# A change to a kernel

A Trainium2 kernel in raw Bass. Each change is traced through the code before it is run; then its result is given, and at the end why.

## The inputs

From the reference program:

~~~python
D_MODEL = 1024
BATCH = 1
SEQ = 512
DEPTH = 2
DEC_BATCH = 1
DEC_SEQ = 32
PAST_LEN = 1024
CHUNK = 64
N_EVEN = (DEPTH + 1) // 2
N_ODD = DEPTH // 2
EPS = 1e-6
A_CHUNK = 128
A_WIDTH = D_MODEL // 2
A_HEADS = 4
A_GROUP = A_WIDTH // A_HEADS
B_HEAD_DIM = 64
B_Q_HEADS = (D_MODEL // 2) // B_HEAD_DIM
B_KV_HEADS = 2
B_GROUPS = B_Q_HEADS // B_KV_HEADS
B_WINDOW = 128
B_WIN_CHUNKS = B_WINDOW // CHUNK
B_QW = B_Q_HEADS * B_HEAD_DIM
B_KW = B_KV_HEADS * B_HEAD_DIM
ROPE_DIMS = B_HEAD_DIM // 4
ROPE_THETA = 500000.0
AB_IN = 2 * A_WIDTH + B_QW + 2 * B_KW
AB_OUT = A_WIDTH + B_QW
C_WINDOWS = (2, 4, 8, 16)
C_GROUPS = len(C_WINDOWS)
C_GROUP = D_MODEL // C_GROUPS
C_HIST = max(C_WINDOWS) - 1
D_FF = -(-8 * D_MODEL // (3 * 256)) * 256
kernel_name = 'hybrid_streaming_encoder_step'
_drawn_inputs = setup_inputs
def setup_inputs(seed: int = 0) -> dict:
    key = jax.random.key(seed)
    ks = jax.random.split(key, 18)
    f32 = jnp.float32
    nrm = lambda k, shape, s: jax.random.normal(k, shape, f32) * s
    return {
        'x_prompt': nrm(ks[0], (BATCH, SEQ, D_MODEL), 1.0),
        'x_sample': nrm(ks[1], (DEC_BATCH, DEC_SEQ, D_MODEL), 1.0),
        'cache_b_k': nrm(ks[2], (N_EVEN, DEC_BATCH, B_WINDOW, B_KV_HEADS, B_HEAD_DIM), 1.0),
        'cache_b_v': nrm(ks[3], (N_EVEN, DEC_BATCH, B_WINDOW, B_KV_HEADS, B_HEAD_DIM), 1.0),
        'state_c_pool': nrm(ks[4], (N_ODD, DEC_BATCH, C_HIST, D_MODEL), 1.0),
        'norm_g': 1.0 + nrm(ks[5], (DEPTH, 4, D_MODEL), 0.05),
        'ab_w_in': nrm(ks[6], (N_EVEN, D_MODEL, AB_IN), D_MODEL ** -0.5),
        'a_ln_g': 1.0 + nrm(ks[7], (N_EVEN, A_WIDTH), 0.05),
        'a_ln_b': nrm(ks[8], (N_EVEN, A_WIDTH), 0.02),
        'a_ws': nrm(ks[9], (N_EVEN, A_HEADS, A_CHUNK, A_CHUNK), A_CHUNK ** -0.5),
        'a_bs': 1.0 + nrm(ks[10], (N_EVEN, A_HEADS, A_CHUNK), 0.05),
        'b_sinks': nrm(ks[11], (N_EVEN, B_Q_HEADS), 0.5),
        'ab_w_out': nrm(ks[12], (N_EVEN, AB_OUT, D_MODEL), AB_OUT ** -0.5),
        'c_w': nrm(ks[13], (N_ODD, C_GROUPS, C_GROUP, C_GROUP), C_GROUP ** -0.5),
        'c_scale': 1.0 + nrm(ks[14], (N_ODD, D_MODEL), 0.05),
        'ffn_w_in': nrm(ks[15], (DEPTH, D_MODEL, 2 * D_FF), D_MODEL ** -0.5),
        'ffn_w_out': nrm(ks[16], (DEPTH, D_FF, D_MODEL), D_FF ** -0.5),
    }
def setup_inputs(seed=0):
    import zlib
    import numpy as np
    out = dict(_drawn_inputs(seed))
    spreads = {}
    factors = {'a_ln_b': 2.956, 'b_sinks': 8.0}
    for name, (base, spread) in spreads.items():
        noise = np.random.default_rng([zlib.crc32(name.encode()), seed]).standard_normal(out[name].shape)
        drawn = base * np.exp(spread * noise) if base else spread * noise
        out[name] = __import__('jax').numpy.asarray(drawn.astype(out[name].dtype))
    for name, factor in factors.items():
        out[name] = (out[name] * factor).astype(out[name].dtype)
    return out
~~~

## The kernel

This version passes the check below. Parts that the changes do not touch are left out, as marked.

~~~python
from contextlib import ExitStack
import concourse.bass as bass
import numpy as np
from concourse import mybir
F32 = mybir.dt.float32
F32R = mybir.dt.float32r
ACT = mybir.ActivationFunctionType
ALU = mybir.AluOpType
AX = mybir.AxisListType
P = 128
D = 1024
KC = D // P
SEQ, DEC, PAST = 512, 32, 1024
TOK = SEQ + DEC
CUT = 2 * P
DFF = 2816
FC = DFF // P
CHUNK = 64
NCH = SEQ // CHUNK
HD = 64
AW = 512
AH = 4
NQ, NKV = 8, 2
ROPE, THETA = 16, 500000.0
# ... lines 25 to 29 left out
SCALE = HD ** -0.5
TILES = [(t * P, P) for t in range(SEQ // P)] + [(SEQ, DEC)]
NT = len(TILES)
# ... lines 33 to 37 left out
GATE_BANKS = (0, 2, 4, 0)
FIRST_BANKS = ((5, 6), (3, 4), (5, 6), (3, 4), (5, 6))
FIRST_BLOCKS = (*((t, j) for t in range(3) for j in range(2)), *((t, 2) for t in range(3)), *((3, j) for j in range(3)),
                *((t, 3) for t in range(4)), *((4, j) for j in range(4)))
TURN_BEFORE = {(1, 0): 2, (0, 2): 3, (0, 3): 4}
# ... lines 43 to 49 stand in the diff
CARRY = 16
C_AFTER = ((15, 16), (22, 24))
STAGE = {
    (0, 1): {"sum": 1, "spread": 3, "scale": (3, 5, 7, 9), "fold": 11, "pre": 13, "again": 15, "x": (15, 17, 19, 21)},
    (1, 0): {"sum": 0, "spread": 1, "scale": (1, 2, 3, 4), "fold": 6, "pre": 8, "rows": (7, 7, 8, 8),
             "keep": (9, 9, 10, 10), "bands": (11, 11, 12, 12, 13, 13, 14, 14)},
    (2, 0): {"sum": 20, "spread": 21, "scale": (21, 22, 23, 24), "fold": 26, "pre": 28, "again": 29,
             "x": (29, 30, 31, 32)},
    (1, 1): {"sum": 2, "spread": 4, "scale": (4, 5, 7, 8), "fold": 10, "pre": 12, "rows": (10, 11, 11, 15, 15, 16),
# ... lines 59 to 66 stand in the diff
    seq = [("in", j) for j in range(14)] + [("out", u) for u in range(len(OUT_DEPTHS))]
    for layer in range(2):
        for b in range(2):
            for u in range(2 * FC):
# ... lines 71 to 77 stand in the diff
                    seq.append(("c", 0, C_AFTER[0].index(n)))
    return seq
UNITS = unit_sequence()
AT = {unit: m for m, unit in enumerate(UNITS)}
U_IN, U_OUT = AT["in", 0], AT["out", 0]
GU_PASS = {(layer, b): range(AT["gu", layer, b, 0], AT["gu", layer, b, 2 * FC - 1] + 1)
# ... lines 84 to 89 stand in the diff
    return KC * s + d + 1
def add_count(s, d):
    return (KC - 1) * s + d
# ... lines 93 to 100 stand in the diff
    if UNITS[m][0] == "fo":
        a, b = PIECES[UNITS[m][3] % 4]
        return (b - a) * P
    return UNIT
def out_order(e):
    return [step for step, (_, b) in enumerate(OUT_STEPS) if b in (None, OUT_STEPS[e][1])].index(e)
# ... lines 107 to 112 left out
def stepper(chain):
    due = [next(chain, None)]
    def run(slot):
        while due[0] is not None and due[0] <= slot:
            due[0] = next(chain, None)
    return run
LAST, LATER = 1 << 20, 0.5
# ... lines 120 to 130 left out
def pooling_matrices():
# ... lines 132 to 134 left out
    for w in POOLS:
# ... lines 136 to 139 left out
        rows = np.zeros((P, DEC))
# ... lines 141 to 144 left out
def build(nc, x_prompt, x_sample, cache_k, cache_v, state, norm_g, ab_w_in, ln_g, ln_b, a_ws, a_bs, b_sinks,
          ab_w_out, c_w, c_scale, ffn_w_in, ffn_w_out, constants,
          y_p, y_s, bk_p, bv_p, cp_p, bk_s, bv_s, cp_s, av_s):
    with ExitStack() as ctx:
        def sb(name, shape, dt=F32, scope=ctx):
            return scope.enter_context(nc.sbuf_tensor(name, shape, dt))
        def sem(name):
            return ctx.enter_context(nc.semaphore(name))
        ps = ctx.enter_context(nc.psum_tensor("ps", [P, 8 * 512], F32))
        def flat(b, c0, n, p=P):
            return ps[0:p, b * 512 + c0:b * 512 + c0 + n]
# ... lines 156 to 159 left out
        def width(b):
            return TOK - CUT if b else CUT
        def frames(b):
            return slice(CUT, TOK) if b else slice(0, CUT)
# ... lines 164 to 169 left out
        whi = sb("whi", [P, NSPLIT, UNIT], F32R)
        wlo = sb("wlo", [P, NSPLIT, UNIT], F32R)
# ... lines 172 to 175 left out
        tmp2 = sb("tmp2", [P, 2, TOK])
        ident = sb("ident", [P, P])
# ... lines 178 to 185 left out
        rs = sb("rs", [P, 6])
# ... lines 187 to 189 left out
        def gain(layer, j, k):
            c = (layer * 4 + j) * KC + k
            return gains[:, c:c + 1]
# ... lines 193 to 233 left out
        with ExitStack() as inner_a:
            half_a = [sb(name, [P, FC, CUT], F32R, inner_a) for name in ("mhi_a", "mlo_a")]
            with ExitStack() as inner_b:
                half_b = [sb(name, [P, FC, TOK - CUT], F32R, inner_b) for name in ("mhi_b", "mlo_b")]
            with ExitStack() as pool_b:
                rows_b = sb("rows_b", [P, 3, D], F32, pool_b)
                z_b = sb("z_b", [P, KC, TOK - CUT], F32, pool_b)
                band_later = sb("band_later", [P, 4, P + CARRY], F32, pool_b)
                band_sample = sb("band_sample", [P, 4, DEC], F32, pool_b)
                gain_row = sb("gain_row", [P, D], F32, pool_b)
# ... lines 244 to 256 stand in the diff
        x_loaded = [sem(f"x_loaded{i}") for i in range(NT)]
        ident_loaded, gains_loaded, rope_loaded = sem("ident_loaded"), sem("gains_loaded"), sem("rope_loaded")
        ws_loaded, bs_loaded, ln_loaded = sem("ws_loaded"), sem("bs_loaded"), sem("ln_loaded")
        sinks_loaded, kc_loaded, vc_loaded = sem("sinks_loaded"), sem("kc_loaded"), sem("vc_loaded")
        hist_loaded, band_loaded = sem("hist_loaded"), sem("band_loaded")
        set_up, set_sample, set_stats, set_gaps = sem("set_up"), sem("set_sample"), sem("set_stats"), sem("set_gaps")
        gains_turned, gains_ready = sem("gains_turned"), sem("gains_ready")
        first_turned, x_squared = sem("first_turned"), sem("x_squared")
        first_scaled, first_kept = sem("first_scaled"), sem("first_kept")
        first_hi, first_lo, va_done = sem("first_hi"), sem("first_lo"), sem("va_done")
        ws_turned, wm_ready, kc_turned, kc_ready = sem("ws_turned"), sem("wm_ready"), sem("kc_turned"), sem("kc_ready")
        first_rms, first_rstd = sem("first_rms"), sem("first_rstd")
        first_spread, first_r_ready = sem("first_spread"), sem("first_r_ready")
        def sems(name, n=2):
            return [sem(f"{name}{i}") for i in range(n)]
        z_out, z_added, sq_summed, rooted = sems("z_out"), sems("z_added"), sems("sq_summed"), sems("rooted")
        rstd_done, rstd_spread, r_kept = sems("rstd_done"), sems("rstd_spread"), sems("r_kept")
        z_scaled, h_added, h_squared, sq_added = sems("z_scaled"), sems("h_added"), sems("h_squared"), sems("sq_added")
        x_scaled, x_hi_done, x_lo_done = sems("x_scaled"), sems("x_hi_done"), sems("x_lo_done")
        guarded, c_gain_ready = sem("guarded"), sem("c_gain_ready")
        x_hi, x_lo = sem("x_hi"), sem("x_lo")
        va_gelu, va_stats, va_bn, ln_rms_ready = sem("va_gelu"), sem("va_stats"), sem("va_bn"), sem("ln_rms_ready")
        ln_rstd_ready, va_normed, va_scaled, va_ready = sem("ln_rstd_ready"), sem("va_normed"), sem("va_scaled"), sem("va_ready")
        v_evacuated, rope_swapped, rope_sined, rope_cosined = sem("v_evacuated"), sem("rope_swapped"), sem("rope_sined"), sem("rope_cosined")
        rope_done, k_s_ready, k_turned, k_out_ready = sem("rope_done"), sem("k_s_ready"), sem("k_turned"), sem("k_out_ready")
        gate_done, gate_biased, sinks_ready = sem("gate_done"), sem("gate_biased"), sem("sinks_ready")
        scored, s_masked, topped, peaked = sem("scored"), sem("s_masked"), sem("topped"), sem("peaked")
        shifted, sink_shifted, exp_done, summed = sem("shifted"), sem("sink_shifted"), sem("exp_done"), sem("summed")
        den_ready, rden_ready, p_ready = sem("den_ready"), sem("rden_ready"), sem("p_ready")
        p_turned, p_t_ready, pv_done, att_hi, att_lo = sem("p_turned"), sem("p_t_ready"), sem("pv_done"), sem("att_hi"), sem("att_lo")
        u_evacuated, u_half_out, u_half_done, u_gelu, ya_ready, ya_hi, ya_lo = sem("u_evacuated"), sem("u_half_out"), sem("u_half_done"), sem("u_gelu"), sem("ya_ready"), sem("ya_hi"), sem("ya_lo")
        ya_last, v_copied, v_turned, v_ready, rope_scaled = sem("ya_last"), sem("v_copied"), sem("v_turned"), sem("v_ready"), sem("rope_scaled")
        silu_done, up_mult, m_hi, m_lo = sem("silu_done"), sem("up_mult"), sem("m_hi"), sem("m_lo")
        out_half_done = sem("out_half_done")
# ... lines 291 to 297 stand in the diff
        def first_x(t, i):
            return (tmp, tmp2)[t % 2][:, i, 0:4 * P].rearrange("p (k n) -> p k n", k=4)[:, :, 0:TILES[t][1]]
        def first_cols(x, t, i):
            return x[:, 4 * i:4 * i + 4, TILES[t][0]:TILES[t][0] + TILES[t][1]]
        block = ctx.enter_context(nc.Block())
        @block.sync
        def _(sp):
            rows = ab_w_in[0].rearrange("(k p) n -> p k n", p=P)
            out_rows = ab_w_out[0]
            def raw_free(m):
                if m >= NRAW:
                    sp.wait_ge(w_lo, m - NRAW + 1)
            def tiles(m, n=UNIT):
                return raw[:, m % NRAW, 0:n]
            def load_x(t):
                t0, n = TILES[t]
                src = x_prompt[0, t0:t0 + n, :] if t0 < SEQ else x_sample[0]
                sp.dma_start(x_tok[0:n, t, :], src).then_inc(x_loaded[t], 16)
# ... lines 316 to 329 left out
            sp.dma_start(ws[:, :, :], a_ws[0].rearrange("h i j -> i h j")).then_inc(ws_loaded, 16)
            sp.dma_start(k_cache[:, :], cache_k[0, 0, WIN - CHUNK:WIN].rearrange("t g d -> t (g d)")).then_inc(kc_loaded, 16)
            sp.dma_start(v_s[CHUNK:P, :], cache_v[0, 0, WIN - CHUNK:WIN].rearrange("t g d -> t (g d)")).then_inc(vc_loaded, 16)
# ... lines 333 to 357 left out
            for u, d in enumerate(OUT_DEPTHS):
                m = U_OUT + u
                raw_free(m)
                dst = tiles(m).rearrange("p (k n) -> p k n", k=KC)
                cols = slice(d * P, (d + 1) * P)
# ... lines 363 to 369 left out
            def load(m):
                unit = UNITS[m]
                if unit[0] == "gu":
                    _, layer, _, u = unit
                    col = (u // 2) * P + (u % 2) * DFF
                    src = ffn_w_in[layer].rearrange("(k p) n -> p k n", p=P)[:, :, col:col + P]
                    dst = tiles(m).rearrange("p (k n) -> p k n", k=KC)
                elif unit[0] == "fo":
# ... lines 378 to 380 left out
                    src = ffn_w_out[layer].rearrange("(c p) n -> p c n", p=P)[:, a:b, d * P:(d + 1) * P]
                    dst = tiles(m, (b - a) * P).rearrange("p (c n) -> p c n", n=P)
                else:
                    j = unit[2]
                    src = c_w[0, 2 * j:2 * j + 2].rearrange("g m n -> (g m) n").rearrange("(k p) n -> p k n", p=P)
                    dst = tiles(m).rearrange("p (k n) -> p k n", k=4)
                raw_free(m)
                sp.dma_start(dst, src).then_inc(w_loaded[m % NRAW], 16)
            band_at = P + 2 * TOK
            band_n = 4 * (P + CARRY)
            for m in range(U_OUT + len(OUT_DEPTHS), len(UNITS)):
                if UNITS[m] == ("fo", 0, 1, 8):
                    sp.wait_ge(w_used, FO_PASS[0, 0][-1] + 1)
                    for n, dst in enumerate((band_first, band_second)):
                        c = band_at + n * band_n
                        sp.dma_start(dst[:, :, :].rearrange("p g n -> p (g n)"), constants[:, c:c + band_n])\
                            .then_inc(band_loaded, 16)
                if UNITS[m] == ("gu", 1, 0, 8):
                    sp.wait_ge(w_used, FO_PASS[0, 1][-1] + 1)
                    c = band_at + band_n
                    sp.dma_start(band_later[:, :, :].rearrange("p g n -> p (g n)"), constants[:, c:c + band_n])\
                        .then_inc(band_loaded, 16)
                    c += band_n
                    sp.dma_start(band_sample[:, :, :].rearrange("p g n -> p (g n)"), constants[:, c:c + 4 * DEC])\
                        .then_inc(band_loaded, 16)
# ... lines 406 to 417 stand in the diff
                pe.matmul(out, wh, xh, start=first, stop=False)
                pe.matmul(out, wh, xl, start=False, stop=False)
                return pe.matmul(out, wl, xh, start=False, stop=last)
            def one_half(bank, b, m, tile, hi, lo, k, first, last):
                s = m % NSPLIT
                wh, wl = whi[:, s, tile * P:(tile + 1) * P], wlo[:, s, tile * P:(tile + 1) * P]
                return product(part(bank, b), wh, wl, hi[:, k, frames(b)], lo[:, k, frames(b)], first, last)
# ... lines 425 to 428 left out
            def fill(n, bank, c0=384):
                for _ in range(n):
                    pe.matmul(flat(bank, c0, P), ident[:, :], ident[:, :], start=True, stop=True)
# ... lines 432 to 438 left out
            def turn_first(t):
                t0, n = TILES[t]
# ... lines 441 to 449 left out
            def va_block(t, j):
                t0, n = TILES[t]
# ... lines 452 to 576 left out
            def weigh_values(c):
# ... lines 578 to 587 left out
                for g in range(NKV):
                    cols = slice(g * HD, (g + 1) * HD)
# ... lines 590 to 628 left out
            def sum_squares(s, b, pre):
                if pre:
                    pe.wait_ge(sq_added[b], 4 * s + 4)
                else:
                    pe.wait_ge(z_added[b], add_count(s, KC - 1))
                    if s:
                        pe.wait_ge(rstd_done[b], 2 * s)
                short = pre and s == 1
                for i, t in enumerate(POOL_ROWS[b]):
                    t0, n = TILES[t]
                    if not short:
                        t0, n = t0 + n - P, P
                    mm = pe.matmul(flat(6 + b, i, 1, n), acc[:, 0, t0:t0 + n], ones[:, :], start=True, stop=True)
                mm.then_inc(sq_summed[b], 1)
            def spread(s, b, pre):
                pe.wait_ge(rstd_done[b], stat_count(s, pre))
                if KEPT[s, pre] > 1:
                    pe.wait_ge(r_kept[b], KEPT[s, pre] - 1)
                for i, t in enumerate(POOL_ROWS[b]):
                    w = TILES[t][1]
                    lhs = rs[:, 3 * b + i:3 * b + i + 1].broadcast_to([P, P])
                    mm = pe.matmul(flat(6 + b, P + i * P, w), lhs, ident[:, P - w:P], start=True, stop=True)
                mm.then_inc(rstd_spread[b], 1)
# ... lines 652 to 688 left out
            def ffn_in(layer, b, run):
                for slot, m in enumerate(GU_PASS[layer, b]):
# ... lines 691 to 697 left out
                    if i >= 2:
                        pe.wait_ge(up_mult if j else silu_done, i - 1)
                    if b == 0 and f == 0 and j == 0:
                        pe.wait_ge(z_out[0], z_count(2, KC - 1) if layer else 6)
                        if layer == 0:
                            pe.wait_ge(z_out[1], 6)
                    if b == 0 and f == 1 and j == 0:
                        pe.wait_ge(z_out[1], z_count(1, KC - 1) if layer else 7)
# ... lines 706 to 718 left out
                run(LAST)
            def ffn_out(layer, b, run):
                s = 2 * layer + 1
                n = width(b)
                for slot, m in enumerate(FO_PASS[layer, b]):
                    if UNITS[m][0] == "c":
                        pool_products(m, 0)
                        run(slot)
                        continue
                    d, j = divmod(UNITS[m][3], 4)
# ... lines 729 to 735 stand in the diff
                        pe.wait_ge(m_lo, inner(layer, b, last - 1) + 1)
# ... lines 737 to 743 stand in the diff
                run(LAST)
            def ring_wait(b, n):
                back = n - len(POOL_RING[b])
                pieces, entries = 2 * len(POOL_ROWS[b]), len(BAND_ENTRIES[b])
# ... lines 748 to 753 left out
                else:
                    pe.wait_ge(z_out[b], z_count(2, back - pieces - entries))
# ... lines 756 to 758 left out
            def turn_rows(b, i):
                t, half = POOL_ROWS[b][i // 2], i % 2
                t0, w = TILES[t]
                ring_wait(b, i)
                if i == 0 and b:
                    pe.wait_ge(r_kept[0], KEPT[2, 1])
                pe.wait_ge(h_added[b], 8)
# ... lines 766 to 768 left out
            def band(b, i):
# ... lines 770 to 784 left out
                cols, g = slice(entry * P, (entry + 1) * P), entry // 2
# ... lines 786 to 795 left out
            def pool_products(m, b):
# ... lines 797 to 799 left out
                for e in range(4 * j, 4 * j + 4):
# ... lines 801 to 803 left out
                    pe.wait_ge(d_lo[b], max(i for i, entry in enumerate(BAND_ENTRIES[b])
# ... lines 805 to 810 left out
            def norms(s, b):
                at = STAGE[s, b]
                yield at["sum"]
                sum_squares(s, b, 0)
                yield at["spread"]
                spread(s, b, 0)
                if s == 3:
                    return
                yield at["pre"]
                sum_squares(s, b, 1)
                if s == 1:
                    return
                yield at["again"]
                spread(s, b, 1)
            def pooling(b):
                yield from norms(1, b)
                for i, slot in enumerate(STAGE[1, b]["rows"]):
                    yield slot
                    turn_rows(b, i)
                for i, slot in enumerate(STAGE[1, b]["bands"]):
# ... lines 831 to 850 stand in the diff
            ffn_out(0, 0, idle)
# ... lines 852 to 874 stand in the diff
                act.wait_ge(w_loaded[m % NRAW], loaded(m))
                if m >= NSPLIT:
                    act.wait_ge(w_used, m - NSPLIT + 1)
                n = unit_columns(m)
                act.activation(whi[:, m % NSPLIT, 0:n], raw[:, m % NRAW, 0:n], ACT.Copy).then_inc(w_hi, 1)
            def root_first():
                act.wait_ge(x_squared, NT)
                act.activation(rms[:, 0:NT], ssq[:, :], ACT.Sqrt, scale=1.0 / D, bias=eps[:, :]).then_inc(first_rms, 1)
            def keep_first():
                act.wait_ge(first_spread, 1)
                act.activation(r_pre[:, :], flat(6, P, TOK), ACT.Copy).then_inc(first_r_ready, 1)
            def warm(func):
                act.activation(warmed[:, :], eps[:, :], func)
            act.dma_start(ident[:, :], constants[:, 0:P]).then_inc(ident_loaded, 16)
# ... lines 889 to 893 left out
            act.activation(gains[:, :], flat(7, 0, 72), ACT.Copy).then_inc(gains_ready, 1)
            def high_first(t, i):
                act.wait_ge(first_scaled, 2 * t + i + 1)
                act.activation(first_cols(xhi, t, i), first_x(t, i), ACT.Copy).then_inc(first_hi, 1)
            def keep_first_rows(t):
                for i in range(2):
                    act.wait_ge(first_turned, 2 * t + i + 1)
                    act.activation(first_cols(h, t, i), first_half(t, i), ACT.Copy).then_inc(first_kept, 1)
# ... lines 902 to 980 left out
            def attended_hi(c):
                act.wait_ge(pv_done, c + 1)
                cols, src = attended(c)
# ... lines 984 to 1007 left out
            def root(s, b, pre):
                act.wait_ge(sq_summed[b], stat_count(s, pre))
                short = pre and s == 1 and b
                if short:
                    act.activation(ms[0:DEC, 5:6], flat(7, 2, 1, DEC), ACT.Sqrt, bias=eps[0:DEC, :])
                n = 2 if b == 0 or short else 3
                act.activation(ms[:, 3 * b:3 * b + n], flat(6 + b, 0, n), ACT.Sqrt, bias=eps[:, :]).then_inc(rooted[b], 1)
            def keep_spread(s, b, pre):
                act.wait_ge(rstd_spread[b], KEPT[s, pre])
                dst = r_pre if pre else r_post
                act.activation(dst[:, frames(b)], flat(6 + b, P, width(b)), ACT.Copy).then_inc(r_kept[b], 1)
            def evacuate_z(s, b, d, out, src, scale, squares=1.0):
                act.activation(out, src, ACT.Copy, scale=scale)
                c = frames(b)
                if d == 0:
                    if s:
                        act.wait_ge(rstd_done[b], 2 * s)
                    act.activation(acc[:, 0, c], src, ACT.Square, scale=squares).then_inc(z_out[b], 1)
                else:
                    if d >= 3:
                        act.wait_ge(z_added[b], add_count(s, d - 2))
                    act.activation(tmp2[:, d % 2, c], src, ACT.Square, scale=squares).then_inc(z_out[b], 1)
# ... lines 1030 to 1084 left out
            def ffn_in(layer, b, run):
# ... lines 1086 to 1090 left out
                for slot, m in enumerate(GU_PASS[layer, b]):
# ... lines 1092 to 1100 left out
                    if j == 0:
                        act.wait_ge(w_used, m + 1)
                        if i >= 2:
                            act.wait_ge(up_mult, i - 1)
# ... lines 1105 to 1107 left out
                    else:
                        run(slot)
                        hi_part(m + 4)
                        act.wait_ge(up_mult, i + 1)
                        act.activation(mhi[b][:, f, :], tmp2[:, f % 2, c], ACT.Copy).then_inc(m_hi, 1)
                    run(slot + LATER)
                run(LAST)
            def ffn_out(layer, b, run):
                s = 2 * layer + 1
                for slot, m in enumerate(FO_PASS[layer, b]):
                    if UNITS[m][0] == "c":
                        pool_products(m, 0)
                        run(slot)
                        hi_part(m + 4)
                        run(slot + LATER)
                        continue
# ... lines 1124 to 1135 stand in the diff
            def keep_rows(b, i):
                act.wait_ge(rows_turned[b], i + 1)
                act.wait_ge(rstd_done[b], stat_count(1, 1))
                k, half = i // 2, i % 2
                n = TILES[POOL_ROWS[b][k]][1]
                act.activation((rows_a, rows_b)[b][0:n, k, 512 * half:512 * (half + 1)], flat(pool_bank(b, i), 0, 512, n),
                               ACT.Copy, scale=rs[0:n, 3 * b + k:3 * b + k + 1]).then_inc(rows_kept[b], 1)
            def band_high(b, i):
# ... lines 1144 to 1146 left out
                if entry == "sample":
                    act.activation(xhi[:, :, SEQ:TOK], flat(bank, 0, KC * DEC).rearrange("p (k n) -> p k n", k=KC),
                                   ACT.Copy).then_inc(d_hi[b], 1)
                    return
                if b == 0:
                    act.activation(carry[:, entry, :], flat(bank, CUT, CARRY), ACT.Copy).then_inc(carry_kept, 1)
                t0 = b * CUT
# ... lines 1154 to 1164 left out
            def norms(s, b, power):
                at = STAGE[s, b]
                if not power:
                    yield at["sum"]
                    root(s, b, 0)
                yield at["spread"]
                keep_spread(s, b, 0)
                if s == 3:
                    return
                for p, slot in enumerate(at["scale"]):
                    yield slot + LATER
                    square_pair(s, b, p)
                if not power:
                    yield at["pre"]
                    root(s, b, 1)
                if s == 1:
                    return
                yield at["again"]
                keep_spread(s, b, 1)
                for p, slot in enumerate(at["x"]):
                    yield slot + LATER
                    x_high(s // 2, b, p)
            def pooling(b):
                yield from norms(1, b, b)
                for i, slot in enumerate(STAGE[1, b]["keep"]):
                    yield slot
                    keep_rows(b, i)
                for i, slot in enumerate(STAGE[1, b]["bands"]):
# ... lines 1193 to 1210 stand in the diff
            ffn_in(0, 1, idle)
            warm(ACT.Sqrt)
            ffn_out(0, 0, idle)
            ffn_out(0, 1, stepper(pooling(0)))
            warm(ACT.Silu)
# ... lines 1216 to 1229 stand in the diff
                dve.wait_ge(w_hi, m + 1)
                s, n = m % NSPLIT, unit_columns(m)
                dve.tensor_tensor(wlo[:, s, 0:n], raw[:, m % NRAW, 0:n], whi[:, s, 0:n].bitcast(F32), ALU.subtract)\
                    .then_inc(w_lo, 1)
            def invert_first():
                dve.wait_ge(first_rms, 1)
                dve.reciprocal(rstd[:, 0:NT], rms[:, 0:NT]).then_inc(first_rstd, 1)
# ... lines 1237 to 1290 left out
            half = ROPE // 2
            swap = [*range(half, ROPE), *range(half), *range(ROPE, 32)]
            def rope_parts(r):
# ... lines 1294 to 1298 left out
                src = pair((6, 0, 2, 4, 6)[r])
# ... lines 1300 to 1303 left out
            def rope_sum(r):
# ... lines 1305 to 1312 left out
                dst = q_r[:, 0:4 * SEQ].rearrange("p (c t q) -> p c t q", c=NCH, t=4)[:, :, t, :]
# ... lines 1314 to 1353 left out
            def shift(c):
# ... lines 1355 to 1358 left out
                dst = s_sb[:, b, 0:n * P].rearrange("p (c s) -> p c s", c=n)[:, :, 0:w]
                srcs = [flat(2 + 2 * (c % 2) + g, 0, npg * P).rearrange("p (c s) -> p c s", c=npg)[:, :, 0:w]
                        for g in range(NKV)]
                scale = SCALE
# ... lines 1363 to 1365 left out
                if c == NCH:
# ... lines 1367 to 1370 left out
                    srcs, scale = [dst[:, g:g + 1, :] for g in range(NKV)], 1.0
# ... lines 1372 to 1392 left out
            def attended_lo(c):
                n = DEC if c == NCH else CHUNK
                cols, src = slice(c * CHUNK, c * CHUNK + n), flat(7, 0, 4 * n).rearrange("p (t q) -> p t q", t=4)
# ... lines 1396 to 1427 left out
            def invert(s, b, pre):
                dve.wait_ge(rooted[b], ROOTS[s, b, pre])
                short = pre and s == 1 and b
                if short:
                    dve.reciprocal(rs[0:DEC, 5:6], ms[0:DEC, 5:6])
                n = 2 if b == 0 or short else 3
                dve.reciprocal(rs[:, 3 * b:3 * b + n], ms[:, 3 * b:3 * b + n]).then_inc(rstd_done[b], 1)
# ... lines 1435 to 1461 left out
            def residual_pair(s, b, p):
                c = frames(b)
                src = (z_a, z_b)[b][:, 2 * p:2 * p + 2, :] if s == 2 else z[:, 2 * p:2 * p + 2, c]
                if p:
                    dve.wait_ge(h_added[b], 4 * s + p)
                dve.tensor_tensor(tmp[:, :, c], src, pair_of(r_post, b), ALU.mult).then_inc(z_scaled[b], 1)
                if p >= 2 and s < 3:
                    add_square(s, b, p - 1)
                dve.wait_ge(z_scaled[b], 4 * s + p + 1)
                dve.tensor_tensor(h[:, 2 * p:2 * p + 2, c], h[:, 2 * p:2 * p + 2, c], tmp[:, :, c], ALU.add)\
                    .then_inc(h_added[b], 1)
# ... lines 1473 to 1556 left out
            def ffn_out(layer, b, run):
                for slot, m in enumerate(FO_PASS[layer, b]):
                    if UNITS[m][0] == "c":
                        pool_products(m, 0)
                        run(slot)
                        lo_part(m + 4)
                        continue
                    d, j = divmod(UNITS[m][3], 4)
                    if j == 3:
                        add_z(2 * layer + 1, b, d)
                    run(slot)
                    if m + 4 < len(UNITS):
                        lo_part(m + 4)
                run(LAST)
            def band_low(b, i):
# ... lines 1572 to 1579 left out
                t0 = b * CUT
# ... lines 1581 to 1587 left out
            def norms(s, b, power):
                at = STAGE[s, b]
                yield at["sum"]
                if power:
                    guard(s, b, 0)
                else:
                    invert(s, b, 0)
                for p, slot in enumerate(at["scale"]):
                    yield slot
                    if p == 0:
                        dve.wait_ge(r_kept[b], KEPT[s, 0])
                    residual_pair(s, b, p)
                if s == 3:
                    return
                yield at["fold"]
                add_square(s, b, 3)
                fold_squares(s, b)
                yield at["pre"]
                if power:
                    guard(s, b, 1)
                else:
                    invert(s, b, 1)
                if s == 1:
                    return
                for p, slot in enumerate(at["x"]):
                    yield slot
                    if p == 0:
                        dve.wait_ge(r_kept[b], KEPT[s, 1])
                    x_scale(s // 2, b, p)
                    if p:
                        x_low(s // 2, b, p - 1)
                yield at["x"][-1] + 1
                x_low(s // 2, b, 3)
            def pooling(b):
                yield from norms(1, b, b)
                for i, slot in enumerate(STAGE[1, b]["bands"]):
                    yield slot
                    band_low(b, i)
                yield from norms(2, b, b)
            idle = lambda slot: None
            ffn_in(0, 0, stepper(norms(0, 1, 1)))
            ffn_in(0, 1, idle)
            ffn_out(0, 0, idle)
# ... lines 1631 to 1647 stand in the diff
            pool.memset(ssq[:, :], 1.0)
            pool.memset(minus_half[:, :], -0.5)
            pool.memset(ones[:, :], 1.0 / D).then_inc(set_up, 1)
            pool.memset(k_s[:, DEC:CHUNK], 0.0)
            pool.memset(mask_s[:, 0:DEC], 0.0)
# ... lines 1653 to 1656 left out
            for t, (t0, n) in enumerate(TILES):
                pool.wait_ge(va_normed, t + 1)
                pool.tensor_tensor(va[0:n, t, :], va[0:n, t, :], ln_gb[0:n, 0, :], ALU.mult).then_inc(va_scaled, 1)
            for t, (t0, n) in enumerate(TILES):
                pool.wait_ge(va_scaled, t + 1)
                pool.tensor_tensor(va[0:n, t, :], va[0:n, t, :], ln_gb[0:n, 1, :], ALU.add).then_inc(va_ready, 1)
            pool.wait_ge(va_ready, NT)
            pool.dma_start(av_s[0, 0].rearrange("t h c -> t (h c)"), va[0:DEC, NT - 1, :]).then_inc(out_stored, 16)
# ... lines 1665 to 1672 left out
            for c in range(NCH + 1):
# ... lines 1674 to 1677 left out
                pool.tensor_tensor(p, p, rden[:, b, 0:n].unsqueeze(2).broadcast_to([P, n, w]), ALU.mult).then_inc(p_ready, 1)
            for t in range(AH - 1):
                pool.wait_ge(u_gelu, t + 1)
                pool.wait_ge(gate_biased, t + 1)
                pool.tensor_tensor(gated[:, t, :], gated[:, t, :], u_raw[:, t, :], ALU.mult).then_inc(ya_ready, 1)
# ... lines 1683 to 1725 left out
~~~

## The check

Each version is built for the chip and then run in the instruction-level simulator with its race detector on. The run must end, and the outputs must be finite and agree with the reference within bounds. A version can fail by a data race, a semaphore race, a deadlock, NaN or inf, wrong values, a read of memory that it has not written, or a refusal by the build. The simulator fills memory that was never written with NaN and refuses most reads of bytes that still belong to an earlier tile. The race detector takes semaphore waits and drains, with what follows from them, as order. Queue order serves between TensorE's matmuls and transposes, except in the row-tile case below; on another engine it does not order a compute instruction's write after an earlier compute instruction's read, whatever the distance. It also counts as data races, when nothing orders them, two engines on one PSUM bank and 32-partition quadrant, reads included; two matmuls from different row tiles of one tiling mode into one bank and quadrant; and two Pool instructions in which different Q7 cores both read or both write the same 16 partitions, the cores being counted from each operand's start partition. A wait on an engine's compute instruction covers its earlier compute instructions. Most reads of SBUF or PSUM bytes last written under another tensor's name are refused, padding included.

## Change 1, to the kernel above

~~~diff
--- before.py
+++ after.py
@@ -43,7 +43,7 @@
 OUT_DEPTHS = (*range(KC), 2, 3)
 OUT_STEPS = [(0, None), (1, None)] + [(u, 0) for u in range(2, KC)] + [(u, 1) for u in range(4, KC + 2)]
 OUT_BANKS = (2, 4, 0, 2, 4, 0, 2, 4, 0, 2, 4, 0, 2, 4)
-FILL_ROPE, FILL_GATE, FILL_TAIL = 20, 5, (4, 5)
+FILL_ROPE, FILL_GATE, FILL_TAIL = 20, 5, 4
 POOL_RING = ((4, 5, 0, 1), (4, 5, 6))
 POOL_ROWS = ((0, 1), (2, 3, 4))
 BAND_ENTRIES = (tuple(range(KC)), (0, 1, 2, 3, "sample", 4, 5, 6, 7))
@@ -59,8 +59,10 @@
              "keep": (14, 14, 15, 15, 16, 16), "bands": (17, 17, 18, 18, 19, 19, 20, 20, 21)},
     (2, 1): {"sum": 28, "spread": 30, "scale": (30, 31, 33, 34), "fold": 36, "pre": 38, "again": 40,
              "x": (40, 41, 42, 43)},
-    (3, 0): {"sum": 1, "spread": 2, "scale": (2, 4, 6, 8), "rows": (10, 10, 11, 11)},
+    (3, 1): {"sum": 1, "spread": 2, "scale": (2, 4, 6, 8), "rows": (11, 11, 13, 13, 15, 15)},
+    (3, 0): {"h_rows": (2, 3, 5, 6), "z_rows": (18, 19), "z_more": 29},
 }
+FO_ORDER = ((0, 1), (1, 0))
 UNIT = 8 * P
 NRAW, NSPLIT = 3, 4
 def unit_sequence():
@@ -71,7 +73,7 @@
                 seq.append(("gu", layer, b, u))
                 if layer and b == 0 and u in C_AFTER[1]:
                     seq.append(("c", 1, C_AFTER[1].index(u)))
-        for b in range(2):
+        for b in FO_ORDER[layer]:
             for n in range(4 * KC):
                 seq.append(("fo", layer, b, n))
                 if layer == 0 and b and n in C_AFTER[0]:
@@ -84,6 +86,8 @@
            for layer in range(2) for b in range(2)}
 FO_PASS = {(layer, b): range(AT["fo", layer, b, 0], AT["fo", layer, b, 4 * KC - 1] + 1)
            for layer in range(2) for b in range(2)}
+def out_bank(layer, b, d):
+    return 2 * FO_ORDER[layer].index(b) + d % 2
 def inner(layer, b, f):
     return (2 * layer + b) * FC + f
 def z_count(s, d):
@@ -93,8 +97,6 @@
 KEPT = {(0, 0): 1, (0, 1): 2, (1, 0): 3, (2, 0): 4, (2, 1): 5, (3, 0): 6}
 def stat_count(s, pre):
     return 2 * s + pre + 1
-TAIL_ORDER = ((2, 0), (3, 0), (4, 0), (2, 1), (3, 1), (4, 1))
-TAIL_DVE = (4,)
 ROOTS = {(s, 0, pre): stat_count(s, pre) for s in range(4) for pre in range(2)}
 ROOTS[3, 1, 0] = 1
 def unit_columns(m):
@@ -244,13 +246,12 @@
                 pool_out = sb("pool_out", [P, D], F32, pool_b)
             with ExitStack() as end_b:
                 y_b = sb("y_b", [P, 3, D], F32, end_b)
+                y_a = sb("y_a", [P, 2, D], F32, end_b)
         with ExitStack() as pool_a:
             rows_a = sb("rows_a", [P, 2, D], F32, pool_a)
             z_a = sb("z_a", [P, KC, CUT], F32, pool_a)
             band_first = sb("band_first", [P, 4, P + CARRY], F32, pool_a)
             band_second = sb("band_second", [P, 4, P + CARRY], F32, pool_a)
-        with ExitStack() as end_a:
-            y_a = sb("y_a", [P, 2, D], F32, end_a)
         mhi, mlo = zip(half_a, half_b)
         w_loaded = [sem(f"w_loaded{i}") for i in range(NRAW)]
         w_hi, w_lo, w_used = sem("w_hi"), sem("w_lo"), sem("w_used")
@@ -291,7 +292,8 @@
         rows_turned, rows_kept, pooled = sems("rows_turned"), sems("rows_kept"), sems("pooled")
         d_hi, d_lo, pool_done = sems("d_hi"), sems("d_lo"), sems("pool_done")
         carry_kept, sample_scaled, pool_out_ready = sem("carry_kept"), sem("sample_scaled"), sem("pool_out_ready")
-        y_turned, y_ready = sems("y_turned"), sems("y_ready", NT)
+        y_turned, y_ready = sem("y_turned"), sems("y_ready", NT)
+        h_rows_turned, h_rows_kept, z_rows_turned, z_last = sem("h_rows_turned"), sem("h_rows_kept"), sem("z_rows_turned"), sem("z_last")
         y_stored, out_stored = sem("y_stored"), sem("out_stored")
         def first_half(t, i):
             return flat(FIRST_BANKS[t][i], 0, 4 * P).rearrange("p (k n) -> p k n", k=4)[:, :, 0:TILES[t][1]]
@@ -406,12 +408,17 @@
                     sp.dma_start(rows_b[DEC:DEC + HIST, 2, :], state[0, 0]).then_inc(hist_loaded, 16)
                     sp.dma_start(gain_row[:, :], norm_g[1, 0].partition_broadcast(P)).then_inc(hist_loaded, 16)
                 load(m)
-            for t, (t0, n) in enumerate(TILES):
-                b = int(t >= 2)
+            for t in range(2, NT):
+                t0, n = TILES[t]
                 sp.wait_ge(y_ready[t], 2)
                 dst = y_p[0, t0:t0 + n, :] if t0 < SEQ else y_s[0]
-                sp.dma_start(dst, (y_a, y_b)[b][0:n, t - 2 * b, :]).then_inc(y_stored, 16)
-            sp.wait_ge(y_stored, 16 * NT)
+                sp.dma_start(dst, y_b[0:n, t - 2, :]).then_inc(y_stored, 16)
+            for half in range(2):
+                for t in range(2):
+                    sp.wait_ge(y_ready[t], half + 1)
+                    cols = slice(512 * half, 512 * (half + 1))
+                    sp.dma_start(y_p[0, t * P:(t + 1) * P, cols], y_a[:, t, cols]).then_inc(y_stored, 16)
+            sp.wait_ge(y_stored, 16 * 7)
         @block.tensor
         def _(pe):
             def product(out, wh, wl, xh, xl, first, last):
@@ -729,7 +736,7 @@
                     first, last = PIECES[j]
                     pe.wait_ge(w_lo, m + 1)
                     if j == 0 and d == 0:
-                        pe.wait_ge(up_mult, inner(layer, 1, FC - 2 + b) + 1)
+                        pe.wait_ge(up_mult, inner(layer, 1, FC - 2 + FO_ORDER[layer].index(b)) + 1)
                     if j == 0 and d >= 2:
                         pe.wait_ge(z_out[b], z_count(s, d - 2))
                     if d == 0:
@@ -737,7 +744,7 @@
                     sl = m % NSPLIT
                     for c in range(first, last):
                         w = slice((c - first) * P, (c - first + 1) * P)
-                        mm = product(flat(2 * b + d % 2, 0, n), whi[:, sl, w], wlo[:, sl, w],
+                        mm = product(flat(out_bank(layer, b, d), 0, n), whi[:, sl, w], wlo[:, sl, w],
                                      mhi[b][:, c, :], mlo[b][:, c, :], c == 0, c == FC - 1)
                     mm.then_inc(w_used, 1)
                     run(slot)
@@ -831,20 +838,48 @@
                     yield slot
                     band(b, i)
                 yield from norms(2, b)
-            def turn_y(b, t, half):
-                t0, w = TILES[t]
-                i = 2 * (t - 2 * b) + half
-                pe.wait_ge(h_added[b], 12 + 2 * half + 2)
+            def turn_y(i):
+                t, half = divmod(i, 2)
+                t0, w = TILES[t + 2]
+                pe.wait_ge(h_added[1], 12 + 2 * half + 2)
                 if i >= 2:
-                    pe.wait_ge(y_ready[0], i - 1)
+                    pe.wait_ge(y_ready[t + 1], half + 1)
                 for q in range(4):
                     mm = pe.transpose(flat(4 + i % 2, q * P, P, w), h[:, 4 * half + q, t0:t0 + w], ident[:, :])
-                mm.then_inc(y_turned[b], 1)
+                mm.then_inc(y_turned, 1)
+            def turn_h(i):
+                t, half = divmod(i, 2)
+                if i == 0:
+                    pe.wait_ge(z_out[1], z_count(3, KC - 1))
+                    pe.wait_ge(h_added[0], 12)
+                if i >= 2:
+                    pe.wait_ge(h_rows_kept, i - 1)
+                for q in range(4):
+                    mm = pe.transpose(flat(half, q * P, P), h[:, 4 * half + q, t * P:(t + 1) * P], ident[:, :])
+                mm.then_inc(h_rows_turned, 1)
+            def turn_z(t, ds):
+                for d in ds:
+                    mm = pe.transpose(flat(4 * (d // 4) + t, d % 4 * P, P), z[:, d, t * P:(t + 1) * P], ident[:, :])
+                return mm
             def last_half():
-                yield from norms(3, 0)
-                for i, slot in enumerate(STAGE[3, 0]["rows"]):
+                yield from norms(3, 1)
+                for i, slot in enumerate(STAGE[3, 0]["h_rows"]):
                     yield slot
-                    turn_y(0, i // 2, i % 2)
+                    turn_h(i)
+                for i, slot in enumerate(STAGE[3, 1]["rows"]):
+                    yield slot
+                    turn_y(i)
+                for t, slot in enumerate(STAGE[3, 0]["z_rows"]):
+                    yield slot
+                    pe.wait_ge(h_rows_kept, 4)
+                    pe.wait_ge(z_out[0], z_count(3, 3))
+                    turn_z(t, range(4)).then_inc(z_rows_turned, 1)
+                yield STAGE[3, 0]["z_more"]
+                pe.wait_ge(z_out[0], z_count(3, 6))
+                pe.wait_ge(y_ready[3], 2)
+                pe.wait_ge(y_ready[4], 2)
+                for t in range(2):
+                    turn_z(t, range(4, 7))
             idle = lambda slot: None
             ffn_in(0, 0, stepper(norms(0, 1)))
             ffn_in(0, 1, idle)
@@ -852,23 +887,13 @@
             ffn_out(0, 1, stepper(pooling(0)))
             ffn_in(1, 0, stepper(pooling(1)))
             ffn_in(1, 1, idle)
-            ffn_out(1, 0, idle)
-            ffn_out(1, 1, stepper(last_half()))
-            fill(FILL_TAIL[0], 0)
-            sum_squares(3, 1, 0)
-            spread(3, 1, 0)
-            fill(FILL_TAIL[1], 0)
-            def turn_y_last(i):
-                t, half = TAIL_ORDER[i]
-                t0, w = TILES[t]
-                pe.wait_ge(h_added[1], 12 + 2 * half + 2)
-                if i == 0:
-                    pe.wait_ge(y_ready[1], 2)
-                for q in range(4):
-                    mm = pe.transpose(flat(i % 6, q * P, P, w), h[:, 4 * half + q, t0:t0 + w], ident[:, :])
-                mm.then_inc(y_turned[1], 1)
-            for i in range(6):
-                turn_y_last(i)
+            ffn_out(1, 1, idle)
+            ffn_out(1, 0, stepper(last_half()))
+            fill(FILL_TAIL, 3)
+            sum_squares(3, 0, 0)
+            pe.wait_ge(z_last, 1)
+            for t in range(2):
+                turn_z(t, range(7, 8)).then_inc(z_rows_turned, 1)
         @block.scalar
         def _(act):
             def hi_part(m):
@@ -1124,12 +1149,21 @@
                     d, j = divmod(UNITS[m][3], 4)
                     if j == 3:
                         act.wait_ge(w_used, m + 1)
-                        evacuate_z(s, b, d, z[:, d, frames(b)], flat(2 * b + d % 2, 0, width(b)), gain(layer, 3, d))
+                        if (layer, b, d) == (1, 0, KC - 1):
+                            evacuate_last(d)
+                            run(LAST)
+                            return
+                        evacuate_z(s, b, d, z[:, d, frames(b)], flat(out_bank(layer, b, d), 0, width(b)), gain(layer, 3, d))
                     run(slot)
                     if m + 4 < len(UNITS):
                         hi_part(m + 4)
                     run(slot + LATER)
                 run(LAST)
+            def evacuate_last(d):
+                src = flat(out_bank(1, 0, d), 0, CUT)
+                act.wait_ge(z_added[0], add_count(3, d - 2))
+                act.activation(tmp2[:, d % 2, frames(0)], src, ACT.Square).then_inc(z_out[0], 1)
+                act.activation(z[:, d, frames(0)], src, ACT.Copy, scale=gain(1, 3, d)).then_inc(z_last, 1)
             def pool_bank(b, n):
                 ring = POOL_RING[b]
                 return ring[n % len(ring)]
@@ -1193,18 +1227,20 @@
                     yield slot
                     band_high(b, i)
                 yield from norms(2, b, b)
-            def keep_y(b, i, t, half, bank):
-                act.wait_ge(y_turned[b], i + 1)
-                n = TILES[t][1]
-                act.activation((y_a, y_b)[b][0:n, t - 2 * b, 512 * half:512 * (half + 1)], flat(bank, 0, 512, n), ACT.Copy)\
-                    .then_inc(y_ready[t], 1)
             def last_half():
-                yield from norms(3, 0, 0)
-                for i, slot in enumerate(STAGE[3, 0]["rows"]):
+                yield from norms(3, 1, 0)
+                for i, slot in enumerate(STAGE[3, 0]["h_rows"]):
                     yield slot
-                    act.wait_ge(y_turned[0], i + 1)
-                    act.activation(y_a[:, i // 2, 512 * (i % 2):512 * (i % 2 + 1)], flat(4 + i % 2, 0, 512), ACT.Copy)\
-                        .then_inc(y_ready[i // 2], 1)
+                    act.wait_ge(h_rows_turned, i + 1)
+                    act.activation(y_a[:, i // 2, 512 * (i % 2):512 * (i % 2 + 1)], flat(i % 2, 0, 512), ACT.Copy)\
+                        .then_inc(h_rows_kept, 1)
+                for i, slot in enumerate(STAGE[3, 1]["rows"]):
+                    yield slot
+                    act.wait_ge(y_turned, i + 1)
+                    t, half = divmod(i, 2)
+                    n = TILES[t + 2][1]
+                    act.activation(y_b[0:n, t, 512 * half:512 * (half + 1)], flat(4 + i % 2, 0, 512, n), ACT.Copy)\
+                        .then_inc(y_ready[t + 2], 1)
             idle = lambda slot: None
             act.wait_ge(c_gain_ready, 1)
             ffn_in(0, 0, stepper(norms(0, 1, 1)))
@@ -1216,14 +1252,9 @@
             ffn_in(1, 0, stepper(pooling(1)))
             ffn_in(1, 1, idle)
             warm(ACT.Sqrt)
-            ffn_out(1, 0, idle)
-            ffn_out(1, 1, stepper(last_half()))
-            root(3, 1, 0)
-            keep_spread(3, 1, 0)
-            for i in range(6):
-                if i not in TAIL_DVE:
-                    t, half = TAIL_ORDER[i]
-                    keep_y(1, i, t, half, i % 6)
+            ffn_out(1, 1, idle)
+            ffn_out(1, 0, stepper(last_half()))
+            root(3, 0, 0)
         @block.vector
         def _(dve):
             def lo_part(m):
@@ -1631,17 +1662,17 @@
             ffn_out(0, 1, stepper(pooling(0)))
             ffn_in(1, 0, stepper(pooling(1)))
             ffn_in(1, 1, idle)
-            ffn_out(1, 0, idle)
-            ffn_out(1, 1, stepper(norms(3, 0, 0)))
-            invert(3, 1, 0)
-            dve.wait_ge(r_kept[1], KEPT[3, 0])
-            for p in range(4):
-                residual_pair(3, 1, p)
-            for i in TAIL_DVE:
-                t, half = TAIL_ORDER[i]
-                n = TILES[t][1]
-                dve.wait_ge(y_turned[1], i + 1)
-                dve.tensor_copy(y_b[0:n, t - 2, 512 * half:512 * (half + 1)], flat(i % 6, 0, 512, n)).then_inc(y_ready[t], 1)
+            ffn_out(1, 1, idle)
+            ffn_out(1, 0, stepper(norms(3, 1, 0)))
+            invert(3, 0, 0)
+            dve.wait_ge(rstd_done[0], stat_count(3, 0))
+            dve.wait_ge(h_rows_kept, 4)
+            for half in range(2):
+                for t in range(2):
+                    dve.wait_ge(z_rows_turned, 2 * half + t + 1)
+                    y = y_a[:, t, 512 * half:512 * (half + 1)]
+                    dve.scalar_tensor_tensor(y, flat(4 * half + t, 0, 512), rs[:, t:t + 1], y, ALU.mult, ALU.add)\
+                        .then_inc(y_ready[t], 1)
         @block.gpsimd
         def _(pool):
             pool.memset(eps[:, :], EPS)
~~~

### Trace

1. The diff, hunk by hunk.
- `FILL_TAIL` becomes the integer 4.
- `STAGE` gains `(3, 1)` and a new `(3, 0)`. `FO_ORDER = ((0, 1), (1, 0))` appears.
- `unit_sequence` walks `FO_ORDER[layer]`, so layer 1 does half 1 before half 0.
- `out_bank` picks the PSUM bank. `TAIL_ORDER` and `TAIL_DVE` go.
- `y_a` moves into `end_b`, after `y_b`, over the bytes of `half_b` and `pool_b`.
- Semaphores: `y_turned` becomes one; `h_rows_turned`, `h_rows_kept`, `z_rows_turned` and `z_last` are added.
- SP stores tiles 2 to 4 whole, and tiles 0 and 1 by halves.
- PE `ffn_out`: the `up_mult` wait and the output bank follow position in the order.
- PE gets `turn_y`, `turn_h`, `turn_z` and a new `last_half`; its tail is `fill(FILL_TAIL, 3)`, `sum_squares(3, 0, 0)`, then the last transposes.
- ACT gets `evacuate_last`, a new `last_half`, and `root(3, 0, 0)` at the end.
- DVE does norms (3, 1) inside the pass, then `invert(3, 0, 0)` and four `scalar_tensor_tensor`.

2. Banks of the output passes. Layer 0: half 0 has index 0, banks 0 and 1; half 1 has banks 2 and 3, as before. Layer 1: half 1 has index 0, banks 0 and 1; half 0 has index 1, so `out_bank(1, 0, d) = 2 + d % 2`. Thus d=0 is bank 2, d=1 is bank 3, d=6 is bank 2 and d=7 is bank 3. The first pass waits on `up_mult` for inner index 20, the second for 21, by position as before. The exact banks of the gate and up products lie in left-out lines.

3. Memory of `y_a`. `y_b` takes 3·1024·4 = 12288 bytes and `y_a` 8192, together 20480. `mhi_b` alone is 22·288·4 = 25344 bytes, so both sit over `mhi_b`, which the (1,1) pass reads. ACT writes `y_a` only after `h_rows_turned`, whose transposes PE issues in the (1,0) pass after every (1,1) product; PE matmuls complete in program order. `mhi_a` lies in the outer scope and is untouched. Each `y_a` byte is written by the h copies before DVE reads it back. Closed.

4. Does the stepper in pass (1,0) hang? At slot 1 PE runs `sum_squares(3, 1, 0)`, waiting `z_added[1]` ≥ 28, which DVE gives at the end of pass (1,1). ACT `root` waits `sq_summed[1]` ≥ 7; DVE `invert` waits `rooted[1]` ≥ 1; PE `spread` at slot 2 waits `rstd_done[1]` ≥ 7; ACT then makes `r_kept[1]` = 6, which is what DVE awaits at its slot 2. PE's units through slot 3 need splits that DVE issued four units earlier. No cycle there.

5. `turn_h`, slots 2, 3, 5, 6, writes banks 0, 1, 0, 1. Trip 0 waits `z_out[1]` ≥ 32, so ACT has finished with both banks of pass (1,1), and `h_added[0]` ≥ 12. Trip 2 waits `h_rows_kept` ≥ 1, trip 3 waits ≥ 2. ACT reads `flat(i % 2, ...)` into `y_a[:, i // 2, ...]`, matching.

6. `turn_y`, slots 11, 11, 13, 13, 15, 15, banks 4 and 5. Trip 0 needs `h_added[1]` ≥ 14, trip 1 needs 16; DVE pairs at slots 2, 4, 6, 8 reach 16. Trip 2 (tile 3, half 0) waits `y_ready[2]` ≥ 1, which is trip 0's copy. Trip 5 (tile 4, half 1) waits `y_ready[3]` ≥ 2, which is trip 3's copy. Sound.

7. `turn_z`. Slots 18 and 19 write d 0..3 into banks 0 and 1 after `h_rows_kept` ≥ 4 and `z_out[0]` ≥ 28. Slot 29 writes d 4..6 into banks 4 and 5 after `z_out[0]` ≥ 31 (d=6 leaves at slot 27) and `y_ready[4]` ≥ 2. The last pair uses d=7 after `z_last` ≥ 1. DVE waits 1, 2, 3, 4 and reads banks 0, 1, 4, 5 in that order, so the final transposes meet no reader of their banks.

8. The tail values. `evacuate_last` squares first, raising `z_out[0]` to 32, then writes z and `z_last`. `tmp2[:, 1]` is protected by `z_added[0]` ≥ 26. `sum_squares(3, 0, 0)` waits for 28. `rooted[0]` reaches 7, matching `ROOTS`. `rs[:, t]` holds one value per token, and rows of `y_a` are tokens, so z·r + h is the right sum. The operands are one PSUM tensor, one SBUF tensor and a pointer scalar in SBUF, within VectorE's limit of one PSUM tensor. The stores count 3 + 4 = 7.

9. What does `fill(FILL_TAIL, 3)` meet? It issues `pe.matmul(flat(bank, c0, P), ...)` four times with bank 3 and c0 384: bank 3, columns 384 to 511, all partitions. By step 2 the output of d=7 is also in bank 3. At slot 31 PE ends its products with `mm.then_inc(w_used, 1)`, then `run(slot)` and `run(LAST)`. The PE chain's last yield was slot 29, so nothing is left to wait on. The fill follows with no wait of its own.

10. The other side: ACT at slot 31 has `act.wait_ge(w_used, m + 1)` and enters `evacuate_last(7)`, where `src = flat(out_bank(1, 0, d), 0, CUT)` is bank 3, columns 0 to 255. It reads it twice, Square and Copy. It starts only once the last product is complete, the moment from which the fill may also run. Does any earlier PE wait cover these reads? The nearest are `z_out[0]` ≥ z_count(3, 5) at slot 28 and ≥ z_count(3, 6) at slot 29, both before d=7. The waits that would cover the reads, `z_added[0]` ≥ 28 in `sum_squares` and `z_last` ≥ 1, come after the fill. Disjoint columns do not help: the Trainium skill's PSUM page says a TensorE write and a ScalarE read in the same bank and quadrant collide whatever the addresses. The removed tail filled bank 0 while d=7 of its last pass sat in bank 3, so it had no such overlap.

11. Weighing. Steps 3 to 8 show no hang, wrong count or wrong operand. Step 9's four matmuls and step 10's two reads share bank 3 on all four quadrants, unordered on every schedule. The PE waits inside `ffn_out` precede d=7's last product and cannot order ACT's read of it. The forecast is a data race reported as a PSUM bank conflict between the tail fill and ACT's last evacuation.

Verdict before the run: it fails with a data race (chance of passing: 4 in 100).

### Result

The version failed with a data race.

~~~text
PsumBankConflict: PSUM bank conflict (core 0): Activation READ(ps) and the earlier PE WRITE(ps) both use PSUM bank 3, partitions 0-31, and nothing orders them: the earlier instruction is PE instruction #7844 and engine Activation is only synchronized with PE instructions through #7840.
Prior Instruction I-9486 :  PE Matmult out=[dt.float32@ps_set+1920:[[4096, 128], [1, 128]]] in=[dt.float32@ident_set:[[128, 128], [1, 128]], dt.float32@ident_set:[[128, 128], [1, 128]]] start_tensor_calc=True stop_tensor_calc=True tile_size=(128, 128) tile_position=(0, 0) 
Current Instruction I-11561 : ACT Activation wait:S[z_added0]>=26 out=[dt.float32@tmp2_set+544:[[1088, 128], [1, 256]]] in=[dt.float32@ps_set+1536:[[4096, 128], [1, 256]], 0, 1, 0] func=ActivationFunctionType.Square  update:S[z_out0]++1
~~~

## Trying a fix

Steps 9 and 10 found it. PE #7844 is the last of four fill matmuls, `ps_set+1920` being bank 3 column 384; I-11561 is `evacuate_last`'s Square at `ps_set+1536`, column 0. PE's needed wait on ACT is missing. Bank 7 is already released through `h_added[1]`.

~~~diff
--- before.py
+++ after.py
@@ -890,5 +890,5 @@
             ffn_out(1, 1, idle)
             ffn_out(1, 0, stepper(last_half()))
-            fill(FILL_TAIL, 3)
+            fill(FILL_TAIL, 7)
             sum_squares(3, 0, 0)
             pe.wait_ge(z_last, 1)
~~~

Bank 7's last printed reader is ACT's `keep_spread(3, 1, 0)`. DVE awaits its `r_kept[1]` before the residual pairs, and `turn_y` awaits `h_added[1]`, so PE is ordered behind that read and earlier ACT work. Half 0 uses bank 6 for its sum. No count or space changes. The risk is a second fault in the new tail, hidden by the first; the traced waits for `z_last`, `rs` and `y_a` look complete. Chance of passing: 88 in 100.

The patched version passed the check.

The pass confirms that bank 7 takes the four fill matmuls without a conflict and that the rest of the change hid no second fault that the check reports; it was not run on a chip. The patch cures the fault by moving the fill off the bank that ACT reads. It adds no wait, keeps the fill free to overlap `evacuate_last`, and gives up no part of the change.

## Why change 1 failed

The check text and the Trainium skill's PSUM page give the deciding rule: accesses of two engines to one bank and quadrant that nothing orders conflict, reads included, even at different columns.

Before the change, bank 0 was safe for the tail fill. Half 1 ran last in banks 2 and 3, and in that pass `sum_squares(3, 0, 0)` had already waited for `z_added[0]` ≥ 28, behind ACT's last read of half 0's banks. That `add_z` counts `z_added` only after ACT's `z_out` is inferred, since its body is left out.

A chip would be exposed too: by that page an overlap raises `PSUM_COLLISION` and can corrupt the ACT read. This was not run there.

The trace in hindsight. Steps 9 and 10 decided it, and both hold. The recount agrees on `z_count(3, 7)` = 32, `z_count(3, 6)` = 31, `add_count(3, 5)` = 26, `add_count(3, 7)` = 28, and seven stores. Step 2 left the gate and up banks open because those lines are left out. The patched version keeps the new order, `y_a`, the transposes and the split stores.

To carry over. When a pass order or bank formula changes, recompute which bank the last evacuation reads, and check every filler matmul after that pass against it by bank and quadrant. Columns do not separate them. Where bank and quadrant are shared, a wait before the filler that follows the other engine's read makes it safe; a wait placed after the filler does not cover it.
